# A change to a kernel

A Trainium2 kernel in raw Bass. Each change is traced through the code before it is run; then its result is given, and at the end why.

## The inputs

From the reference program:

~~~python
D_MODEL = 1024
BATCH = 1
SEQ = 128
DEPTH = 2
DEC_BATCH = 1
DEC_SEQ = 512
PAST_LEN = 128
GRID_W = 64
BLOCK = 128
A_HEADS = 8
A_KV_HEADS = 2
A_HEAD_DIM = 64
WINDOW = 128
B_HEADS = 4
B_DK = 128
B_DV = 128
CHUNK = 64
SHORT_CONV = 3
C_HEADS = 8
C_Q_LORA = 384
C_KV_LORA = 256
C_NOPE = 128
C_ROPE = 64
C_V = 128
D_FF = 2816
FFN_CONV = 3
ROPE_BASE = 10000.0
EPS = 1e-6
N_MOD = 6
A_Q = A_HEADS * A_HEAD_DIM
A_KV = A_KV_HEADS * A_HEAD_DIM
B_QK = B_HEADS * B_DK
B_VW = B_HEADS * B_DV
B_CONV_CH = 2 * B_QK + B_VW
EVEN_IN = A_Q + 2 * A_KV + B_CONV_CH + B_VW + 4 * B_HEADS
EVEN_OUT = A_Q + B_VW
ODD_IN = C_Q_LORA + C_KV_LORA + C_ROPE
kernel_name = "hybrid_diffusion_prefix_trunk_step"
~~~

The reference program's inputs, by name, type and shape:

~~~text
x_prompt: float32 [1, 128, 1024]
x_sample: float32 [1, 512, 1024]
cache_attn_k: float32 [1, 1, 128, 2, 64]
cache_attn_v: float32 [1, 1, 128, 2, 64]
state_delta_fwd: float32 [1, 1, 4, 128, 128]
state_delta_bwd: float32 [1, 1, 4, 128, 128]
cache_mla_ckv: float32 [1, 1, 128, 256]
cache_mla_kpe: float32 [1, 1, 128, 64]
c: float32 [1, 1024]
c_ctx: float32 [1024]
w_mod: float32 [2, 1024, 6144]
b_mod: float32 [2, 6144]
norm_pre: float32 [2, 2, 1024]
norm_post: float32 [2, 2, 1024]
ffn_w_up: float32 [2, 1024, 5632]
ffn_conv: float32 [2, 3, 5632]
ffn_w_down: float32 [2, 2816, 1024]
ev_w_in: float32 [1, 1024, 2832]
ev_conv: float32 [1, 3, 1536]
ev_a_log: float32 [1, 2, 4]
ev_dt_bias: float32 [1, 2, 4]
ev_sink: float32 [1, 8]
ev_out_norm: float32 [1, 128]
ev_w_out: float32 [1, 1024, 1024]
od_w_in: float32 [1, 1024, 704]
od_q_norm: float32 [1, 384]
od_kv_norm: float32 [1, 256]
od_w_q_up: float32 [1, 384, 1536]
od_w_kv_up: float32 [1, 256, 2048]
od_w_out: float32 [1, 1024, 1024]
~~~

## The kernel

This version passes the check below. Parts that the changes do not touch are left out, as marked.

~~~python
from contextlib import ExitStack
import numpy as np
import concourse.bass as bass
from concourse import mybir
ALU = mybir.AluOpType
ACT = mybir.ActivationFunctionType
AX_X = mybir.AxisListType.X
F32 = mybir.dt.float32
F32R = mybir.dt.float32r
P = 128
D = 1024
KD = D // P
PROMPT, SAMPLE, PAST = 128, 512, 128
P0, S0 = 1, 130
TW = 644
# ... lines 16 to 20 left out
A_HEADS, A_HD = 8, 64
A_Q, A_KV = 512, 128
B_HEADS = 4
C_HEADS, C_Q, C_KV, C_NOPE, C_ROPE, C_V = 8, 384, 256, 128, 64, 128
D_FF = 2816
FCH = D_FF // P
FH = FCH // 2
# ... lines 28 to 31 left out
V_C, V_PRE, V_POST, V_ECONV, V_QN, V_KVN, V_ON = 0, 16, 48, 80, 116, 119, 121
V_FCONV, V_BMOD = 128, 392
(C_ID, C_ONES, C_SWAP, C_TRIU, C_TRIL) = range(5)
C_AMASK, C_COS, C_SIN = 5, 9, 13
# ... lines 36 to 39 left out
N_CONST = C_LEVEL + LEVELS
# ... lines 41 to 81 left out
def build(nc, a, outs):
    BL = block_table()
    N0_EVEN_IN, N0_EVEN_OUT, N0_FFN0 = 0, 23, 31
# ... lines 85 to 93 left out
    def S(name):
        if name not in sems:
            sems[name] = stack.enter_context(nc.semaphore(name))
        return sems[name]
# ... lines 98 to 102 left out
        before = NORMS[:[name for name, _, _ in NORMS].index(tag)]
# ... lines 104 to 131 left out
    def place(name, shape, off, dt=F32):
        return nc.alloc_sbuf_tensor_at(name, [P] + shape, dt, offset=BASE + 4 * off)
# ... lines 134 to 136 left out
    R_F = region(KD * TW)
    R_RAW = region(2 * KMAX * P)
    R_W = region(4 * KMAX * P)
    R_CONST = region(17 * P)
# ... lines 141 to 146 left out
    R_T = region(6 * al(TW))
    R_A = region((NT + 3) * P + 16 + SAMPLE)
# ... lines 149 to 158 left out
    CT = place("consts", [N_CONST, P], R_CONST)
    VC = place("vec_cols", [512], R_VC)
    MOD = [place(f"mod{l}", [96], R_MOD + 96 * l) for l in range(2)]
# ... lines 162 to 176 left out
    MROW0 = place("mod_first_rows", [512], R_T + 1024)
    VR = [place(f"vec_rows{b}", [P], R_T + P * b) for b in range(4)]
# ... lines 179 to 185 left out
    KTOK = place("k_tok", [NT, 4, P], R_F)
    VTOK = place("v_tok", [NT, 4, P], R_F + NT * 4 * P)
    gate_at = [R_T + 5 * al(TW)]
    def gate(name, n):
        o = gate_at[0]
        gate_at[0] += al(n)
        assert gate_at[0] <= R_T + 6 * al(TW)
# ... lines 193 to 220 left out
    RB = [blocks(f"r_blocks{c}", R_T + 512 * c) for c in range(2)]
    DB = [blocks(f"a_blocks{c}", R_T + 512 * c + 256) for c in range(2)]
    KL = [hslot(f"k_state{c}", 9 * c + 8) for c in range(2)]
    ST = [hslot(f"state{c}", 18 + c) for c in range(2)]
    OD = place("o_delta", [4, TW], R_G + 14 * TW)
    MSLOTS = 4
    MW = [place(f"w_mod_raw{s}", [2 * D], R_RAW + s * 2 * D) for s in range(MSLOTS)]
    MROUNDS = 5
    MPARTS = KD * MROUNDS
# ... lines 230 to 236 stand in the diff
    CTXK = place("k_ctx_cols", [PAST], R_T + 1024)
    AV = place("v_attn_tok", [NT + 1, P], R_A)
    AKC = place("k_ctx_rows", [P], R_A + (NT + 1) * P)
    AKO = place("k_out_rows", [P], R_A + (NT + 2) * P)
    SNK = place("sink_b", [8], R_A + (NT + 3) * P)
    SNK8 = place("sink_scaled", [8], R_A + (NT + 3) * P + 8)
    ROTA = place("rotated_a", [SAMPLE], R_A + (NT + 3) * P + 16)
    ONSQ = [place(f"on_sq{s}", [TW], R_G + 6 * TW + s * al(TW)) for s in range(2)]
    ONRL = [place(f"on_rstd{s}", [TW], R_G + 6 * TW + (2 + s) * al(TW)) for s in range(2)]
# ... lines 246 to 265 left out
    CP = [place(f"c_probs{s}", [640], R_T + 640 * s) for s in range(2)]
    CPT = [place(f"c_probs_t{s}", [640], R_T + 1280 + 640 * s) for s in range(2)]
    CSM = place("c_small", [256], R_T + 2560)
    ROT = place("rotated", [512], R_T + 2816)
    PS = stack.enter_context(nc.psum_tensor("ps", [P, 8 * 512], F32))
    def bank(b, n=512, p=P):
        return PS[0:p, b * 512:b * 512 + n]
# ... lines 273 to 276 left out
    def const(c, n=1):
        return CT[:, c, :] if n == 1 else CT[:, c:c + n, :]
# ... lines 279 to 281 left out
    def before(n, by_vector):
        return sum((name in ("even_out", "down", "odd_out")) == by_vector for name, _ in BL[:n])
# ... lines 284 to 306 left out
    ATT = list(range(1, NT)) + [0]
    def att_local(t):
        return (128, 256) if t == 0 else (128 if t == 1 else 0, 384 if t == NT - 1 else 512)
    def att_tiles(t):
        if t == 0:
            return [(128, 0)]
        return ([(0, t - 1)] if t > 1 else []) + [(128, t), (256, NT)] + ([(384, t + 1)] if t < NT - 1 else [])
    def cols(m, s, odd):
        return m[:, :, :].rearrange("p h (b two s) -> p (h b) two s", two=2, s=s)[:, :, odd, :]
    BANK_A, BANK_B, BANK_C = (0, 3), (1, 4), (2, 5)
# ... lines 317 to 322 left out
    def compact1(k, off, b, h, s):
        c0 = k * 512 + off + 32 * h
        return PS[half(b), c0:c0 + 32].rearrange("p (b s) -> p b s", s=s)
    def level_const(k):
        return CT[:, C_LEVEL:, :].rearrange("p c n -> p (c n)")[:, B64 * k:B64 * k + B64].unsqueeze(1).broadcast_to([P, 4, B64])
    def b4(ap):
        return ap.rearrange("p (h c) -> p h c", c=B64)
    def per_head(m, g0):
        return m[:, g0:g0 + 4].unsqueeze(2).broadcast_to([P, 4, P])
    def mod_columns_of(i):
        return (i + 1) // 3, 2 * D * ((i + 1) % 3)
    ALLU = [(t, c + 4 * g2) for t in ATT for c in range(4) for g2 in range(2)]
    A_ROPE = (4, 0, 1, 2, 3)
    ON_AT = [4 + 8 * h for h in range(B_HEADS)]
    def on_head(u, step):
        return ON_AT.index(u - step) if u - step in ON_AT else None
    ODDU = [(h, t) for h in range(C_HEADS) for t in ATT]
    def c_turned(u):
        return sum(1 if t == 0 else 2 for _, t in ODDU[:u])
    def rope_bank(i):
        return 6 if i == 0 else 2 * (odd_blocks(2 * i)[2] % 2)
    def row(m, j):
        return m[:, j, :] if isinstance(j, int) else m[:, bass.ds(j, 1), :].rearrange("p o c -> p (o c)")
    def vcol(base, j):
        return VC[:, base + j:base + j + 1] if isinstance(j, int) else VC[:, bass.ds(j + base, 1)]
    def q4(ap):
        return ap.rearrange("p (h c) -> p h c", c=P)
    def gates(t):
# ... lines 351 to 364 stand in the diff
        act.wait_ge(S("c_pv"), u + 1)
        act.activation(Hh[:, h, TILES[t]:TILES[t] + P], COUT, ACT.Copy).then_inc(S("c_out_hi"), 1)
    with stack:
        block = stack.enter_context(nc.Block())
        @block.sync
        def _(sp):
            def raw_free(n):
                if not isinstance(n, int) or n >= 2:
                    sp.wait_ge(w_lo, n - 1)
            def load(n, src, slot=None, k=None):
# ... lines 375 to 377 left out
                sp.dma_start(RAW[slot][:, 0:k, 0:src.shape[-1]], src).then_inc(w_landed[slot], 16)
# ... lines 379 to 382 left out
            def rows(dst, r0, src):
                sp.dma_start(dst[r0:r0 + src.shape[0], :], src).then_inc(S("vec_landed"), 16)
            consts = a["consts"].rearrange("p (c n) -> p c n", n=P)
            sp.dma_start(CT[:, 0:C_LEVEL, :], consts[:, 0:C_LEVEL, :]).then_inc(S("consts_landed"), 16)
# ... lines 387 to 399 left out
            for t in range(NT):
                src = a["x_prompt"][0] if t == 0 else a["x_sample"][0, (t - 1) * P:t * P, :]
                sp.dma_start(XR[t][:, :], src).then_inc(S("x_landed"), 16)
# ... lines 403 to 405 left out
            for n in range(23):
                if n < E_AB:
                    load(n, ein_v[:, :, (6 + n) * P:(7 + n) * P])
                elif n == E_AB:
                    load(n, ein_v[:, :, 22 * P:22 * P + 16])
                    for dst, name in ((DTB, "ev_dt_bias"), (EAL, "ev_a_log")):
                        src = a[name][0].rearrange("(o d) h -> o (d h)", o=1).broadcast_to([P, 8])
                        sp.dma_start(dst[:, :], src).then_inc(S("side_landed"), 16)
# ... lines 414 to 418 left out
            sp.dma_start(CT[:, C_LEVEL:, :], consts[:, C_LEVEL:, :]).then_inc(S("consts_landed"), 16)
            sp.wait_ge(proj_done, N0_EVEN_IN + 23)
            for c, name in enumerate(("state_delta_fwd", "state_delta_bwd")):
                sp.dma_start(ST[c][:, :, :], a[name][0, 0].rearrange("h k v -> k h v")).then_inc(S("side_landed"), 16)
            sp.dma_start(AKC[:, :], a["cache_attn_k"][0, 0].rearrange("t g d -> t (g d)")).then_inc(S("attn_side_landed"), 16)
            sp.dma_start(AV[:, NT, :], a["cache_attn_v"][0, 0].rearrange("t g d -> t (g d)")).then_inc(S("attn_side_landed"), 16)
            sp.dma_start(SNK[:, :], a["ev_sink"].broadcast_to([P, 8])).then_inc(S("attn_side_landed"), 16)
            def mod_load(u):
                if u >= MSLOTS:
                    sp.wait_ge(S("mod_done"), KD + u - MSLOTS + 1)
# ... lines 429 to 437 left out
            sp.dma_start(new_v[0, 0].rearrange("t g d -> t (g d)"), AV[:, 0, :]).then_inc(S("out_written"), 16)
            sp.wait_ge(S("mod_done"), KD + MPARTS)
# ... lines 440 to 468 left out
            for h in range(C_HEADS):
                nr, nq, nk, nv = odd_blocks(h)
                c0 = h * (C_NOPE + C_ROPE)
                if h % 2 == 0:
                    c1 = c0 + C_NOPE
# ... lines 474 to 476 left out
                if h % 2 == 0:
                    raw_free(nv)
                    for x in range(2):
                        c1 = 2 * P * (h + x) + P
                        sp.dma_start(RAW[nv % 2][:, x:4:2, :], kvup_v[:, :, c1:c1 + P]).then_inc(w_landed[nv % 2], 16)
# ... lines 482 to 496 left out
        def _(pool):
# ... lines 498 to 505 left out
            pool.wait_ge(S("mod_done"), 4)
            zero_gaps(S("gpsimd_filled"), *H2)
            pool.wait_ge(S("x_turned"), 2 * NT)
            pool.wait_ge(S("mod_done"), KD)
# ... lines 510 to 517 left out
            for r in range(NT):
# ... lines 519 to 535 left out
                for c in range(2):
                    mask = CT[:, (C_TRIU, C_TRIL)[c]:(C_TRIU, C_TRIL)[c] + 1, :].broadcast_to([P, 4, P])
                    pool.tensor_tensor(DQ[c][:, :, :], DQ[c][:, :, :], mask, ALU.mult).then_inc(S("decay_masked"), 1)
# ... lines 539 to 569 left out
        def _(act):
            def hi(n, slot=None, k=None, landed=None):
                slot = n % 2 if slot is None else slot
                k = BL[n][1] if k is None else k
                act.wait_ge(w_landed[slot], landed_by(n) if landed is None else landed)
                if not isinstance(n, int) or n >= 2:
                    act.wait_ge(proj_done, n - 1)
                act.activation(WH[slot][:, 0:k, :], RAW[slot][:, 0:k, :], ACT.Copy).then_inc(w_hi, 1)
            def squares(tag, src, ready, count):
                for k in range(count):
# ... lines 580 to 582 left out
                    act.activation(SQ[k % 2][:, 0:TW], src(k), ACT.Square).then_inc(S("norm_sq"), 1)
# ... lines 584 to 586 left out
            def inverse_root(tag, features):
# ... lines 588 to 590 left out
                act.activation(RST[:, :], RST[:, :], ACT.Exp, scale=-0.5).then_inc(S("norm_rstd"), 1)
            def pre_norm(tag, l, i, ready, between=None):
# ... lines 593 to 601 left out
                for k in range(KD):
                    for q, c0, c1 in CONDS:
                        act.wait_ge(*of("scaled", tag, 2 * k + q + 1))
                        col = 2 * (3 * i * 8 + k) + q
                        act.activation(Hh[:, k, c0:c1], TN[k % 3][:, c0:c1], ACT.Identity,
                                       bias=MOD[l][:, col:col + 1]).then_inc(S("norm_hh"), 1)
# ... lines 608 to 621 left out
            act.activation(SCE[:, :], VC[:, 0:16], ACT.Exp, scale=-1.0).then_inc(S("exp_c"), 1)
            for t in range(NT):
                act.wait_ge(S("x_turned"), 2 * t + 1)
                act.activation(X[:, 0:4, TILES[t]:TILES[t] + P], bank(6).rearrange("p (k c) -> p k c", c=P),
                               ACT.Copy).then_inc(S("x_evac_a"), 1)
# ... lines 627 to 641 left out
            def l2_root(c):
# ... lines 643 to 645 left out
                act.activation(halves(RL[c % 2][:, :]), pair(4 + 2 * (c % 2)), ACT.Ln, bias=EPSC[:, 0:1]).then_inc(S("norm_ln"), 1)
                act.wait_ge(*of("ln", "l2", c + 1))
                act.activation(RL[c % 2][:, :], RL[c % 2][:, :], ACT.Exp, scale=-0.5).then_inc(S("norm_rstd"), 1)
                if c + 2 < 8:
                    l2_square(c + 2)
            def gate_exps():
# ... lines 652 to 654 left out
                act.activation(ZA[:, :], ZA[:, :], ACT.Exp, scale=-1.0).then_inc(S("gate_act"), 1)
                act.wait_ge(S("gate_act"), 2)
                act.activation(ZA[:, :], ZA[:, :], ACT.Ln, bias=1.0).then_inc(S("gate_act"), 1)
                act.activation(gates(BETA), abv(1), ACT.Exp, scale=-1.0).then_inc(S("gate_act"), 1)
                act.activation(EAL[:, :], EAL[:, :], ACT.Exp).then_inc(S("gate_act"), 1)
            def k_rows(t):
                act.wait_ge(S("kv_turned"), 2 * t + 1)
                act.activation(KTOK[:, t, :, :], q4(bank(4 + 2 * (t % 2))), ACT.Copy).then_inc(S("k_tok"), 1)
            for n in range(23):
# ... lines 664 to 667 left out
                if n < E_AB:
# ... lines 669 to 671 left out
                    act.activation(halves(U[n % 2][:, :]), pair(b), ACT.Copy).then_inc(S("e_u"), 1)
                    act.activation(halves(Y[n % 2][:, :]), pair(b), ACT.Copy,
                                   scale=VC[:, V_ECONV + 12 + n:V_ECONV + 13 + n]).then_inc(evac_a, 1)
                elif n == E_AB:
                    act.activation(halves(AB[0:16, :]), pair(b, p=16), ACT.Copy).then_inc(evac_a, 1)
                elif n < E_GATE:
                    act.activation(halves(QA[:, n - E_QA, :]), pair(b), ACT.Copy).then_inc(evac_a, 1)
# ... lines 679 to 692 left out
                if n == E_QA + 5:
                    act.wait_ge(S("decay_sums"), 1)
                    act.activation(EB[:, :], GC[:, :], ACT.Exp).then_inc(S("gate_exp"), 1)
                    act.activation(EK[:, :], GT[:, :], ACT.Exp).then_inc(S("gate_exp"), 1)
# ... lines 697 to 702 left out
            for r in range(NT):
                for c in range(2):
# ... lines 705 to 708 left out
                    act.activation(QG[c][:, :, :], q4(bank(BANK_B[c])), ACT.Exp).then_inc(S("eg"), 1)
                    act.wait_ge(*both("d_abs", c, r + 1))
                    act.activation(DQ[c][:, :, :], DQ[c][:, :, :], ACT.Exp, scale=-1.0).then_inc(S("d_exp"), 1)
# ... lines 712 to 718 left out
                def z_copy(lv):
                    for c in range(2):
                        act.wait_ge(*both("z_done", c, LEVELS * r + lv + 1))
                        rows = slice(0, P) if lv < LEVELS - 1 else half(c)
                        act.activation(ZS[c][rows, :, :], b4(PS[rows, BANK_A[c] * 512:BANK_A[c] * 512 + 256]), ACT.Copy
                                       ).then_inc(S("z_written"), 1)
                z_copy(1)
                for c in range(2):
                    t = tile_of(r, c)
                    g0 = 8 * t + 4 * c
                    for h in range(4):
                        last = act.activation(VB[c][:, h, :], VTOK[:, t, h, :], ACT.Copy, scale=BETA[:, g0 + h:g0 + h + 1])
                    last.then_inc(S("vb_ready"), 1)
                if r == 0:
                    act.wait_ge(S("va_turned"), 1)
                    act.activation(AV[:, 0:4, :], q4(bank(7)), ACT.Copy).then_inc(S("v_rows"), 1)
                for lv in range(2, LEVELS):
                    z_copy(lv)
                    if r == 0 and lv == 3:
                        act.wait_ge(S("va_turned"), 2)
                        act.activation(AV[:, 4, :], bank(7, P), ACT.Copy).then_inc(S("v_rows"), 1)
                for c in range(2):
# ... lines 741 to 743 left out
                    for b in range(2):
                        last = act.activation(RS[c][half(b), :, half(b)], RB[c][half(b), :, :], ACT.Copy)
                    last.then_inc(S("r_diagonal"), 1)
                if r < NT - 1:
                    for c in range(2):
                        act.wait_ge(*both("uw_done", c, r + 1))
                        act.activation(UU[c][:, :, :], q4(bank(BANK_A[c])), ACT.Copy).then_inc(S("u_written"), 1)
            def on_step(u):
                h = on_head(u, 0)
                if h is not None:
                    if h == 0:
                        for c in range(2):
                            act.wait_ge(*both("o_done", c, NT))
                        act.wait_ge(*filled("od_gaps"))
                    if h >= 2:
                        act.wait_ge(*of("stat", "on", 2 * (h - 1)))
                    act.activation(ONSQ[h % 2][:, :], OD[:, h, :], ACT.Square).then_inc(S("norm_sq"), 1)
                for hf in range(2):
                    cs = slice(hf * HW, hf * HW + HW)
                    h = on_head(u, 2 + 2 * hf)
                    if h is not None:
                        act.wait_ge(*of("stat", "on", 2 * h + hf + 1))
                        if h >= 2:
                            act.wait_ge(S("on_gated"), 2 * (h - 1))
                        act.activation(ONRL[h % 2][:, cs], bank(7, HW), ACT.Ln, scale=1.0 / P, bias=EPSC[:, 0:1]
                                       ).then_inc(S("norm_ln"), 1)
                    h = on_head(u, 3 + 2 * hf)
                    if h is not None:
                        act.wait_ge(*of("ln", "on", 2 * h + hf + 1))
                        act.activation(ONRL[h % 2][:, cs], ONRL[h % 2][:, cs], ACT.Exp, scale=-0.5).then_inc(S("norm_rstd"), 1)
                h = on_head(u, 8)
                if h is not None:
                    act.wait_ge(S("on_gated"), 2 * h + 2)
                    act.activation(Hh[:, 4 + h, :], OD[:, h, :], ACT.Copy).then_inc(S("on_hi"), 1)
            def att_out(i, sem):
# ... lines 779 to 804 stand in the diff
                for m in range(8):
                    act.wait_ge(proj_done, n0 + m + 1)
                    hi(n0 + m + 2)
                    f_chunk(tag, l, 0, m, m % 2, evacuated(n0 + m))
                rstd(tag, D)
            out_proj(N0_EVEN_OUT, "post00", 0)
            def ffn(l):
                for half in range(2):
                    n0 = N0_FFN[l] + half * (2 * FH + KD)
                    c0 = FH * (2 * l + half)
                    v0 = V_FCONV + (3 * l + 1) * 2 * FCH + half * FH
                    def body(j, ks):
                        c = c0 + j
                        for b in range(2):
# ... lines 819 to 821 left out
                            hi(n + 2, slot=slot, k=ks, landed=landed_by(n0 + b + 2) + 16 * j)
# ... lines 823 to 826 left out
                            act.activation(halves(U[b][:, :]), pair(2 * slot), ACT.Copy).then_inc(S("f_u"), 1)
                            act.activation(halves(Y[b][:, :]), pair(2 * slot), ACT.Copy, scale=vcol(v0 + b * FCH, j)
# ... lines 829 to 832 left out
                        act.activation(row(Gh, j)[:, 1:643], GP[:, 1:643], ACT.Copy).then_inc(S("g_hi_written"), 1)
# ... lines 834 to 841 left out
                    with act.Fori(0, KD // 2 - 1) as i:
                        for b in range(2):
                            act.wait_ge(proj_done, n1 + b + 1 + 2 * i)
                            hi(n1 + b + 2 + 2 * i, slot=(n1 + b) % 2, k=FH, landed=landed_by(n1 + b + 2) + 16 * i)
                            if half:
                                f_chunk(tag, l, 1, 2 * i + b, b, (evac_v, before(n1, True) + b + 1 + 2 * i))
                    for b in range(2):
                        n = n1 + KD - 2 + b
                        act.wait_ge(proj_done, n + 1)
                        if n + 2 < len(BL):
                            hi(n + 2)
# ... lines 853 to 860 left out
            act.activation(CKV[:, :, 0:PAST], bank(6, 256).rearrange("p (k c) -> p k c", c=P), ACT.Copy).then_inc(S("c_ctx"), 1)
            act.activation(KPT[:, 0:PAST], PS[:, 6 * 512 + 256:6 * 512 + 384], ACT.Copy).then_inc(S("c_ctx"), 1)
            for m in range(6):
# ... lines 864 to 867 left out
                act.activation(halves(dst), pair(2 * (n % 2)), ACT.Copy).then_inc(evac_a, 1)
                if m == 2:
                    squares("cq", lambda k: CQ[:, k, :], lambda k: act.wait_ge(*evacuated(N0_ODD_IN + k)), 3)
                    rstd("cq", C_Q)
                    for k in range(3):
                        act.wait_ge(S("cq_scaled"), k + 1)
                        act.activation(CQh[:, k, :], CQ[:, k, :], ACT.Copy).then_inc(S("cq_hi"), 1)
# ... lines 875 to 878 left out
            for k in range(2):
                act.wait_ge(S("ckv_scaled"), k + 1)
                act.activation(CKh[:, k, :], CKV[:, k, :], ACT.Copy).then_inc(S("ckv_hi"), 1)
            def head_evac(h):
# ... lines 883 to 892 left out
                for n, dst, src in todo:
# ... lines 894 to 898 left out
                    act.activation(dst, src, ACT.Copy).then_inc(evac_a, 1)
            def odd_turned_copy(u):
# ... lines 901 to 904 left out
                if t != 0:
                    act.wait_ge(S("c_turned"), c_turned(u) + 1)
                    act.activation(CPT[s][:, 512:640], PS[:, CTP + 512:CTP + 640], ACT.Copy).then_inc(S("c_pt7"), 1)
                act.wait_ge(S("c_turned"), c_turned(u + 1))
                w = P if t == 0 else 512
                act.activation(CPT[s][:, 0:w], PS[:, CTP:CTP + w], ACT.Copy).then_inc(S("c_pt"), 1)
            head_evac(0)
            for u, (h, t) in enumerate(ODDU):
# ... lines 913 to 919 left out
                act.activation(CP[s][:, 0:w], PS[:, CSC:CSC + w], ACT.Exp, bias=CSM[:, 64 + u:65 + u],
                               scale=(C_NOPE + C_ROPE) ** -0.5, accum_out=CSM[:, 128 + u:129 + u]).then_inc(S("c_exp"), 1)
# ... lines 922 to 931 left out
            for t in range(NT):
                act.wait_ge(S("y_turned"), 2 * t + 1)
                act.activation(XR[t][:, 0:512], bank(6), ACT.Copy).then_inc(S("y_rows_a"), 1)
        @block.vector
        def _(dve):
            steps = {}
            def step(ins, signal="dve_step"):
                steps[signal] = steps.get(signal, 0) + 1
                ins.then_inc(S(signal), 1)
                dve.wait_ge(S(signal), steps[signal])
            def w_rest(n, slot=None, k=None):
                slot = n % 2 if slot is None else slot
                k = BL[n][1] if k is None else k
                dve.wait_ge(w_hi, n + 1)
                dve.tensor_tensor(WL[slot][:, 0:k, :], RAW[slot][:, 0:k, :], WH[slot][:, 0:k, :].bitcast(F32),
                                  ALU.subtract).then_inc(w_lo, 1)
            def sums(tag, count):
                for k in range(count):
# ... lines 950 to 952 left out
                    else:
                        dve.wait_ge(*of("sum", tag, k))
                        dve.tensor_tensor(ACC[:, :], ACC[:, :], SQ[k % 2][:, :], ALU.add).then_inc(S("norm_sum"), 1)
            def pre_norm(tag, l, i):
# ... lines 957 to 964 left out
                for k in range(KD):
                    if k >= 3:
                        dve.wait_ge(*h_ready(tag, k - 3))
                    for q, c0, c1 in CONDS:
                        dve.scalar_tensor_tensor(TN[k % 3][:, c0:c1], X[:, k, c0:c1], PA[l][i][:, 2 * k + q:2 * k + q + 1],
                                                 RST[:, c0:c1], ALU.mult, ALU.mult).then_inc(S("norm_scaled"), 1)
# ... lines 971 to 973 left out
            def post_norm(tag):
                dve.wait_ge(*of("rstd", tag, 1))
                for k in range(KD + 1):
                    if k < KD:
# ... lines 978 to 980 left out
                        dve.tensor_tensor(TN[k % 2][:, :], F[:, k, :], RST[:, :], ALU.mult).then_inc(S("norm_delta"), 1)
                    if k >= 1:
                        dve.wait_ge(*of("delta", tag, k))
                        dve.tensor_tensor(X[:, k - 1, :], X[:, k - 1, :], TN[(k - 1) % 2][:, :], ALU.add).then_inc(S("norm_x"), 1)
# ... lines 985 to 990 left out
            def gains(l, i, part, signal="dve_step"):
                dst, vec, op = ((PA, V_PRE, ALU.add), (PG, V_POST, ALU.mult))[part - 1]
                m0 = 2 * 8 * (3 * i + part)
                v0 = vec + (2 * l + i) * 8
                step(dve.scalar_tensor_tensor(
                    dst[l][i][:, :].rearrange("p (k q) -> p k q", q=2),
                    MOD[l][:, m0:m0 + 16].rearrange("p (k q) -> p k q", q=2), 1.0,
                    VC[:, v0:v0 + 8].unsqueeze(2).broadcast_to([P, 8, 2]), op, ALU.mult), signal)
# ... lines 999 to 1002 left out
            dve.tensor_copy(VC[:, 0:122], bank(4, 122)).then_inc(S("vec_cols"), 1)
# ... lines 1004 to 1010 left out
            for t in range(NT):
                dve.wait_ge(S("x_turned"), 2 * t + 2)
                dve.tensor_copy(X[:, 4:8, TILES[t]:TILES[t] + P], q4(bank(7))).then_inc(S("x_evac_v"), 1)
            dve.wait_ge(*filled("eps"))
            dve.wait_ge(S("mod_done"), KD)
            dve.tensor_copy(MROW0[:, :], bank(0)).then_inc(S("mod_rows"), 1)
# ... lines 1017 to 1022 left out
            for c in range(12):
# ... lines 1024 to 1027 left out
                dve.scalar_tensor_tensor(y[:, 1:643], u[:, 0:642], VC[:, V_ECONV + c:V_ECONV + c + 1], y[:, 1:643],
                                         ALU.mult, ALU.add).then_inc(S("e_conv"), 1)
                dve.wait_ge(S("e_conv"), 2 * c + 1)
                dve.scalar_tensor_tensor(y[:, 1:643], u[:, 2:644], VC[:, V_ECONV + 24 + c:V_ECONV + 25 + c], y[:, 1:643],
                                         ALU.mult, ALU.add).then_inc(S("e_conv"), 1)
# ... lines 1033 to 1049 left out
            for c in range(8):
# ... lines 1051 to 1053 left out
                dve.scalar_tensor_tensor(QKV[:, c, 1:643], QKV[:, c, 1:643], P ** -0.5 if c < 4 else 1.0,
                                         [ACC, RST][c % 2][:, 1:643], ALU.mult, ALU.mult).then_inc(S("l2_done"), 1)
# ... lines 1056 to 1064 left out
            for t in range(NT):
# ... lines 1066 to 1068 left out
                dve.tensor_copy(VTOK[:, t, :, :], q4(bank(5 + 2 * (t % 2)))).then_inc(S("v_tok"), 1)
            ident4 = level_const(L_ID)
            def mod_rows(i):
                dve.wait_ge(S("mod_done"), KD * (i + 2))
                dve.tensor_copy(MROW[:, :], bank(6)).then_inc(S("mod_rows"), 1)
# ... lines 1074 to 1077 left out
            def rope_a(r, part):
# ... lines 1079 to 1086 left out
                else:
                    dve.wait_ge(S("a_rotated"), r + 1)
                    dve.wait_ge(S("a_cosine"), r + 1)
                    dve.tensor_tensor(dst, dst, ROTA[:, :], ALU.add).then_inc(S("a_roped"), 1)
# ... lines 1091 to 1094 left out
            for r in range(NT):
                n0, t0 = LEVELS * r, (LEVELS - 1) * r
                for c in range(2):
# ... lines 1098 to 1101 left out
                    dve.tensor_tensor(DQ[c][:, :, :], q4(bank(BANK_B[c])), per_head(GC, g0), ALU.subtract).then_inc(S("d_args"), 1)
# ... lines 1103 to 1114 left out
                for c in range(2):
                    dve.wait_ge(*both("level_ready", c, n0 + 1))
                    dve.tensor_tensor(TB[c][:, :, :], BS[c][0][:, :, :], ident4, ALU.add).then_inc(S("t_written"), 1)
                    dve.wait_ge(*both("z_done", c, n0 + 1))
                    dve.tensor_tensor(RB[c][:, :, :], b4(bank(BANK_A[c], 256)), ident4, ALU.add).then_inc(S("r_written"), 1)
                for lv in range(1, LEVELS - 1):
# ... lines 1121 to 1147 left out
                    if r == 1 and lv == 3:
                        dve.wait_ge(S("attn_side_landed"), 48)
                        dve.tensor_scalar(SNK8[:, :], SNK[:, :], A_HD ** 0.5, None, ALU.mult).then_inc(S("k_attn"), 1)
# ... lines 1151 to 1159 left out
                for c in range(2):
                    dve.wait_ge(*both("uw_done", c, r + 1))
                    if r < NT - 1:
                        dve.tensor_copy(WT[c][:, :, :], q4(bank(BANK_C[c]))).then_inc(S("w_written"), 1)
                for c in range(2):
                    if r < NT - 1:
                        dve.wait_ge(*both("ws_done", c, r + 1))
                        dve.wait_ge(*both("u_written", c, r + 1))
                        dve.tensor_tensor(VB[c][:, :, :], UU[c][:, :, :], q4(bank(BANK_B[c])), ALU.subtract).then_inc(S("v_new"), 1)
                    else:
                        dve.tensor_copy(VB[c][:, :, :], q4(bank(BANK_A[c]))).then_inc(S("v_new"), 1)
                for c in range(2):
# ... lines 1172 to 1174 left out
                    if r < NT - 1:
                        for h in range(4):
                            q0 = BANK_A[c] * 512 + P * h
                            last = dve.scalar_tensor_tensor(ST[c][:, h, :], ST[c][:, h, :], ELC[c][:, h:h + 1],
                                                            PS[:, q0:q0 + P], ALU.mult, ALU.add)
                        last.then_inc(S("state_done"), 1)
                    else:
                        dve.tensor_copy(ST[c][:, :, :], q4(bank(BANK_A[c]))).then_inc(S("state_done"), 1)
                    dst = OD[:, :, T0:T0 + P]
                    first = r < 2 or (r == NT - 1 and c == 0)
                    if first:
                        dve.tensor_copy(dst, q4(bank(BANK_C[c]))).then_inc(S("o_done"), 1)
                    else:
# ... lines 1188 to 1191 left out
                        dve.tensor_tensor(dst, dst, q4(bank(BANK_C[c])), ALU.add).then_inc(S("o_done"), 1)
            def on_step(u):
                h = on_head(u, 6)
                if h is not None:
                    dve.wait_ge(*of("rstd", "on", 2 * h + 2))
                    dve.scalar_tensor_tensor(OD[:, h, :], OD[:, h, :], VC[:, V_ON:V_ON + 1], ONRL[h % 2][:, :],
                                             ALU.mult, ALU.mult).then_inc(S("on_gated"), 1)
                h = on_head(u, 7)
                if h is not None:
                    dve.wait_ge(S("on_gated"), 2 * h + 1)
                    dve.tensor_tensor(OD[:, h, :], OD[:, h, :], SG[:, h, :], ALU.mult).then_inc(S("on_gated"), 1)
                h = on_head(u, 9)
                if h is not None:
                    if h == 2:
                        dve.wait_ge(S("state_out"), 32)
                    dve.wait_ge(S("on_hi"), h + 1)
                    dve.tensor_tensor(Hl[:, 4 + h, :], OD[:, h, :], Hh[:, 4 + h, :].bitcast(F32), ALU.subtract
                                      ).then_inc(S("on_lo"), 1)
            def rope(dst, b, turned, n):
                dve.wait_ge(turned, n)
# ... lines 1212 to 1261 stand in the diff
                dve.wait_ge(sem, value + m - b)
                sem, value = of("sum", tag, b)
                dve.wait_ge(sem, value + m - b)
                dve.tensor_tensor(ACC[:, :], ACC[:, :], SQ[b][:, :], ALU.add).then_inc(S("norm_sum"), 1)
            def out_evac(n0, tag):
                step(dve.memset(ACC[:, :], 0.0))
                for m in range(8):
                    dve.wait_ge(proj_done, n0 + m + 1)
                    dve.tensor_copy(halves(F[:, m, :]), pair(2 * ((n0 + m) % 2))).then_inc(evac_v, 1)
                    w_rest(n0 + m + 2)
                    add_square(tag, m, m % 2)
            def ffn(l):
                for half in range(2):
                    n0 = N0_FFN[l] + half * (2 * FH + KD)
                    c0 = FH * (2 * l + half)
                    v0 = V_FCONV + 3 * l * 2 * FCH + half * FH
                    def body(j, ks):
                        c = c0 + j
                        for b in range(2):
                            w_rest(n0 + 2 + b + 2 * j, slot=(n0 + b) % 2, k=ks)
                            dve.wait_ge(evac_a, before(n0, False) + b + 1 + 2 * j)
                            y, u = Y[b], U[b]
                            dve.scalar_tensor_tensor(y[:, 1:643], u[:, 0:642], vcol(v0 + b * FCH, j), y[:, 1:643],
                                                     ALU.mult, ALU.add).then_inc(S(f"f_conv{b}"), 1)
                            dve.wait_ge(S(f"f_conv{b}"), 2 * c + 1)
                            last = dve.scalar_tensor_tensor(y[:, 1:643], u[:, 2:644], vcol(v0 + b * FCH + 4 * FCH, j), y[:, 1:643],
                                                            ALU.mult, ALU.add)
# ... lines 1289 to 1293 left out
                        dve.tensor_tensor(GP[:, 1:643], SILU_A[:, 1:643], Y[1][:, 1:643], ALU.mult).then_inc(S("f_gated"), 1)
# ... lines 1295 to 1302 left out
                    if half == 1:
                        dve.wait_ge(evac_v, before(n1, True))
                        dve.wait_ge(S("g_lo_written"), FH * (2 * l + half + 1))
                        step(dve.memset(ACC[:, :], 0.0))
                    def down(i, last):
                        for b in range(2):
# ... lines 1309 to 1314 left out
                            else:
                                dve.tensor_tensor(halves(row(F, m)), pair(2 * slot), halves(row(F, m)), ALU.add
# ... lines 1317 to 1346 left out
            for k in range(2):
                dve.scalar_tensor_tensor(CKV[:, k, PAST:KW], CKV[:, k, PAST:KW], VC[:, V_KVN + k:V_KVN + k + 1], RST[:, :],
                                         ALU.mult, ALU.mult).then_inc(S("ckv_scaled"), 1)
# ... lines 1350 to 1353 left out
            dve.tensor_copy(CROW[:, :, :], bank(6, 256).rearrange("p (k c) -> p k c", c=P)).then_inc(S("c_out_rows"), 1)
# ... lines 1355 to 1372 left out
            for u, (h, t) in enumerate(ODDU):
# ... lines 1374 to 1382 left out
                dve.tensor_scalar(CP[s][:, 0:w], CP[s][:, 0:w], CSM[:, 192 + u:193 + u], None, ALU.mult).then_inc(S("c_normed"), 1)
# ... lines 1384 to 1397 left out
            for t in range(NT):
                dve.wait_ge(S("y_turned"), 2 * t + 2)
                dve.tensor_copy(XR[t][:, 512:1024], bank(7)).then_inc(S("y_rows_v"), 1)
        @block.tensor
        def _(pe):
# ... lines 1403 to 1422 left out
            def stat(sem, src, b=4):
# ... lines 1424 to 1465 left out
            def turn(out, src, rows=P):
                return pe.transpose(out, src, IDENT[0:rows, 0:rows])
# ... lines 1468 to 1545 left out
            def mod_piece(r, k):
# ... lines 1547 to 1556 left out
                if r == 0 and k == 3:
# ... lines 1558 to 1561 left out
                    turn(hb(7, 2), QA[:, 4, P0:P0 + P]).then_inc(S("va_turned"), 1)
# ... lines 1563 to 1683 left out
            pe.wait_ge(S("a_roped"), 5)
            def on_stat(u):
                for hf in range(2):
                    h = on_head(u, 1 + 2 * hf)
                    if h is not None:
                        pe.wait_ge(*of("sq", "on", h + 1))
                        if h == 0 and hf == 0:
                            pe.wait_ge(S("mod_cols"), MROUNDS + 1)
                        else:
# ... lines 1693 to 1747 stand in the diff
            pe.wait_ge(S("on_lo"), B_HEADS)
            pe.wait_ge(*filled("o_attn_gaps"))
            for m in range(8):
                proj(N0_EVEN_OUT + m, H)
            def ffn(l, tag):
                pe.wait_ge(*filled(f"h_gaps{l}"))
                pe.wait_ge(*filled(f"g_edges{l}"))
                for half in range(2):
                    n0 = N0_FFN[l] + half * (2 * FH + KD)
# ... lines 1757 to 1774 left out
            for k in range(2):
                turn(hb(6, k), CROW[:, k, :])
            turn(hb(6, 2), KROW[:, :]).then_inc(S("c_ctx_turned"), 1)
# ... lines 1778 to 1784 left out
            pe.matmul(bank(7), const(C_SWAP), KPT[:, PAST + S0:PAST + S0 + SAMPLE], start=True, stop=True).then_inc(S("k_swapped"), 1)
            pe.wait_ge(S("c_ctx"), 2)
            pe.wait_ge(S("ckv_scaled"), 2)
            for k in range(2):
                turn(hb(6, k), CKV[:, k, PAST + P0:PAST + P0 + P])
            turn(hb(6, 2), KPT[:, PAST + P0:PAST + P0 + P]).then_inc(S("c_out_turned"), 1)
            def head_proj(h):
# ... lines 1792 to 1810 left out
                for kt_tile in range(NT + 1):
                    k0 = 0 if kt_tile == NT else PAST + TILES[kt_tile]
                    q0 = 1024 * slot + 2 * P * kt_tile if kt_tile < 4 else 1024 * (1 - slot) + 2 * P * (kt_tile - 4)
# ... lines 1814 to 1816 left out
            def rope_swap(i):
                nr, _, _, nv = odd_blocks(2 * i)
# ... lines 1819 to 1821 left out
                pe.matmul(bank(rope_bank(i)), const(C_SWAP), QPE[i % 2][:, S0:S0 + SAMPLE], start=True, stop=True).then_inc(S("q_swapped"), 1)
# ... lines 1823 to 1849 left out
            def c_values(u, ahead):
# ... lines 1851 to 1856 left out
                tiles = [(0, 0)] if t == 0 else [(x, 1 + x) for x in range(4)] + [(4, NT)]
# ... lines 1858 to 1896 left out
def kernel(**inputs):
# ... lines 1898 to 1902 left out
    ins = {name: nc.dram_tensor(f"in_{name}", v.shape, mybir.dt.from_np(v.dtype), kind="ExternalInput").ap()
# ... lines 1904 to 1908 left out
~~~

## The check

Each version is built for the chip and then run in the instruction-level simulator with its race detector on. The run must end, and the outputs must be finite and agree with the reference within bounds. A version can fail by a data race, a semaphore race, a deadlock, NaN or inf, wrong values, a read of memory that it has not written, or a refusal by the build. The simulator fills memory that was never written with NaN and refuses most reads of bytes that still belong to an earlier tile.

## Change 1, to the kernel above

~~~diff
--- before.py
+++ after.py
@@ -230,7 +230,7 @@
     MROW = place("mod_rows", [512], R_T + 4 * al(TW))
     SM = [place(f"scores{s}", [512], R_F + 1024 + 512 * s) for s in range(2)]
     PR = [place(f"probs{s}", [512], R_F + 2048 + 512 * s) for s in range(2)]
-    PT = [place(f"probs_t{s}", [512], R_F + 3072 + 512 * s) for s in range(2)]
+    PT2 = [place(f"probs_t{s}", [2, 512], o) for s, o in enumerate((R_F + 3072, R_T + 1152))]
     ASM = place("attn_small", [256], R_F + 4096)
     OA = [place(f"o_attn{s}", [512], R_F + 512 * s) for s in range(2)]
     KW = PAST + TW
@@ -351,14 +351,15 @@
         return t[:, :].rearrange("p (t d h) -> p t d h", d=2, h=4)
     def abv(kind):
         return ABC[:, :].rearrange("p (t d k h) -> p t d k h", d=2, k=2, h=4)[:, :, :, kind, :]
-    def att_copy_a(act, u):
-        t, h = ALLU[u]
-        c0, c1 = att_local(t)
-        act.wait_ge(S("a_turned"), u + 1)
-        if u >= 2:
-            act.wait_ge(S("a_pv"), u - 1)
-        act.activation(PT[u % 2][:, c0:c1], PS[:, 1024 + 512 * (u % 2) + c0:1024 + 512 * (u % 2) + c1], ACT.Copy
-                       ).then_inc(S("a_pt"), 1)
+    ALLP = ALLU[0::2]
+    NP = len(ALLP)
+    def att_copy_a(act, p):
+        c0, c1 = att_local(ALLP[p][0])
+        act.wait_ge(S("a_turned"), p + 1)
+        if p >= 2:
+            act.wait_ge(S("a_pv"), p - 1)
+        src = PS[:, 1024:2048].rearrange("p (g c) -> p g c", g=2)
+        act.activation(PT2[p % 2][:, :, c0:c1], src[:, :, c0:c1], ACT.Copy).then_inc(S("a_pt"), 1)
     CSC, CTP, COUT = 4 * 512, 6 * 512, PS[:, 7 * 512 + 256:7 * 512 + 384]
     def odd_out_hi(act, u):
         h, t = ODDU[u]
@@ -779,26 +780,28 @@
                 t = ATT[i]
                 act.wait_ge(S("oa_turned"), i + 1)
                 act.activation(Hh[:, 0:4, TILES[t]:TILES[t] + P], q4(bank(6)), ACT.Copy).then_inc(S(sem), 1)
-            for u, (t, h) in enumerate(ALLU):
-                s = u % 2
+            for p, (t, c) in enumerate(ALLP):
                 c0, c1 = att_local(t)
-                act.wait_ge(S("a_max"), u + 1)
-                if u >= 2:
-                    act.wait_ge(S("a_turned"), u - 1)
-                act.activation(PR[s][:, c0:c1], SM[s][:, c0:c1], ACT.Exp, bias=ASM[:, 64 + u:65 + u],
-                               scale=A_HD ** -0.5, accum_out=ASM[:, 128 + u:129 + u]).then_inc(S("a_exp"), 1)
-                act.activation(ASM[:, 192 + u:193 + u], SNK[:, h:h + 1], ACT.Exp, bias=ASM[:, 64 + u:65 + u]
-                               ).then_inc(S("a_sink"), 1)
-                if u >= 1:
-                    att_copy_a(act, u - 1)
-                if u in (2, 3):
-                    if u == 2:
-                        act.wait_ge(S("mod_done"), KD + MPARTS)
-                    hi(N0_EVEN_OUT + u - 2)
-                on_step(u)
-                if u % 8 == 3 and t != ATT[0]:
+                act.wait_ge(S("a_max"), p + 1)
+                if p:
+                    act.wait_ge(S("a_turned"), p)
+                for s in range(2):
+                    u = 2 * p + s
+                    act.activation(PR[s][:, c0:c1], SM[s][:, c0:c1], ACT.Exp, bias=ASM[:, 64 + u:65 + u],
+                                   scale=A_HD ** -0.5, accum_out=ASM[:, 128 + u:129 + u]).then_inc(S("a_exp"), 1)
+                act.wait_ge(S("a_sink_below"), p + 1)
+                act.activation(ASM[:, 192 + 2 * p:194 + 2 * p], ASM[:, 192 + 2 * p:194 + 2 * p], ACT.Exp).then_inc(S("a_sink"), 1)
+                if p:
+                    att_copy_a(act, p - 1)
+                if p == 1:
+                    act.wait_ge(S("mod_done"), KD + MPARTS)
+                    hi(N0_EVEN_OUT)
+                    hi(N0_EVEN_OUT + 1)
+                on_step(2 * p)
+                on_step(2 * p + 1)
+                if p % 4 == 1 and t != ATT[0]:
                     att_out(ATT.index(t) - 1, "oa_hi")
-            att_copy_a(act, len(ALLU) - 1)
+            att_copy_a(act, NP - 1)
             att_out(NT - 1, "oa_hi")
             def out_proj(n0, tag, l):
                 act.preload_act_table_set("natural_log_exp_and_others")
@@ -1212,50 +1215,57 @@
                 step(dve.tensor_tensor(ROT[:, :], bank(b), CT[:, C_SIN:C_SIN + 4, :].rearrange("p a b -> p (a b)"), ALU.mult))
                 step(dve.tensor_tensor(dst, dst, CT[:, C_COS:C_COS + 4, :].rearrange("p a b -> p (a b)"), ALU.mult))
                 return dve.tensor_tensor(dst, dst, ROT[:, :], ALU.add)
-            def att_scale(u):
-                t, h = ALLU[u]
+            def att_scale(p):
+                t, c = ALLP[p]
                 i = ATT.index(t)
-                dve.wait_ge(S("a_sink"), u + 1)
-                step(dve.tensor_tensor(ASM[:, u:u + 1], ASM[:, 128 + u:129 + u], ASM[:, 192 + u:193 + u], ALU.add))
-                step(dve.reciprocal(ASM[:, u:u + 1], ASM[:, u:u + 1]))
-                dve.wait_ge(S("a_pv"), u + 1)
-                if u % 8 == 0 and i >= 2:
+                u = 2 * p
+                dve.wait_ge(S("a_sink"), p + 1)
+                step(dve.tensor_tensor(ASM[:, u:u + 2], ASM[:, 128 + u:130 + u], ASM[:, 192 + u:194 + u], ALU.add))
+                step(dve.reciprocal(ASM[:, u:u + 2], ASM[:, u:u + 2]))
+                dve.wait_ge(S("a_pv"), p + 1)
+                if p % 4 == 0 and i >= 2:
                     dve.wait_ge(S("oa_turned"), i - 1)
-                q0 = (4 + u % 2) * 512 + 64 * h
-                dve.tensor_scalar(OA[i % 2][:, 64 * h:64 * h + 64], PS[:, q0:q0 + 64], ASM[:, u:u + 1], None, ALU.mult
-                                  ).then_inc(S("oa_scaled"), 1)
+                out = OA[i % 2][:, :].rearrange("p (g c d) -> p c g d", g=2, d=A_HD)[:, c]
+                dve.tensor_tensor(out, bank(4 + p % 2, P).rearrange("p (g d) -> p g d", g=2),
+                                  ASM[:, u:u + 2].unsqueeze(2).broadcast_to([P, 2, A_HD]), ALU.mult).then_inc(S("oa_scaled"), 1)
             def att_lo(i):
                 t = ATT[i]
                 dve.wait_ge(S("oa_hi"), i + 1)
                 dve.tensor_tensor(Hl[:, 0:4, TILES[t]:TILES[t] + P], q4(bank(6)),
                                   Hh[:, 0:4, TILES[t]:TILES[t] + P].bitcast(F32), ALU.subtract).then_inc(S("oa_lo"), 1)
-            for u, (t, h) in enumerate(ALLU):
-                s = u % 2
+            for p, (t, c) in enumerate(ALLP):
                 c0, c1 = att_local(t)
-                dve.wait_ge(S("a_scores"), u + 1)
-                if u >= 2:
-                    dve.wait_ge(S("a_exp"), u - 1)
-                dve.tensor_tensor_reduce(SM[s][:, c0:c1], PS[:, 512 * s + c0:512 * s + c1],
-                                         CT[:, C_AMASK:C_AMASK + 4, :].rearrange("p a b -> p (a b)")[:, c0:c1],
-                                         1.0, SNK8[:, h:h + 1], ALU.add, ALU.max, ASM[:, u:u + 1]).then_inc(S("a_rowmax"), 1)
-                dve.wait_ge(S("a_rowmax"), u + 1)
-                dve.tensor_scalar(ASM[:, 64 + u:65 + u], ASM[:, u:u + 1], -A_HD ** -0.5, None, ALU.mult).then_inc(S("a_max"), 1)
-                if u >= 2:
-                    att_scale(u - 2)
-                if u % 8 == 4 and t != ATT[0]:
+                dve.wait_ge(S("a_scores"), p + 1)
+                for s in range(2):
+                    u, h = 2 * p + s, c + 4 * s
+                    if p:
+                        dve.wait_ge(S("a_exp"), u - 1)
+                    dve.tensor_tensor_reduce(SM[s][:, c0:c1], PS[:, 512 * s + c0:512 * s + c1],
+                                             CT[:, C_AMASK:C_AMASK + 4, :].rearrange("p a b -> p (a b)")[:, c0:c1],
+                                             1.0, SNK8[:, h:h + 1], ALU.add, ALU.max, ASM[:, u:u + 1]).then_inc(S("a_rowmax"), 1)
+                u = 2 * p
+                dve.wait_ge(S("a_rowmax"), u + 2)
+                dve.tensor_scalar(ASM[:, 64 + u:66 + u], ASM[:, u:u + 2], -A_HD ** -0.5, None, ALU.mult).then_inc(S("a_max"), 1)
+                dve.wait_ge(S("a_max"), p + 1)
+                dve.tensor_tensor(ASM[:, 192 + u:194 + u], ASM[:, 64 + u:66 + u],
+                                  SNK[:, :].rearrange("p (g c) -> p c g", g=2)[:, c], ALU.add).then_inc(S("a_sink_below"), 1)
+                if p >= 2:
+                    att_scale(p - 2)
+                if p % 4 == 2 and t != ATT[0]:
                     att_lo(ATT.index(t) - 1)
-                if u == 0:
+                if p == 0:
                     mod_rows(MROUNDS - 1)
-                if u == 3:
+                if p == 1:
                     mod_out(MROUNDS - 1)
-                if u in (3, 4):
-                    w_rest(N0_EVEN_OUT + u - 3)
-                if 5 <= u < 12:
-                    i = u - 4
-                    gains(i // 4, i // 2 % 2, 1 + i % 2)
+                    w_rest(N0_EVEN_OUT)
+                    w_rest(N0_EVEN_OUT + 1)
+                if p == 2:
+                    for i in range(1, 8):
+                        gains(i // 4, i // 2 % 2, 1 + i % 2)
                 on_step(u)
-            att_scale(len(ALLU) - 2)
-            att_scale(len(ALLU) - 1)
+                on_step(u + 1)
+            att_scale(NP - 2)
+            att_scale(NP - 1)
             att_lo(NT - 1)
             def add_square(tag, m, b):
                 sem, value = of("sq", tag, b + 1)
@@ -1693,55 +1703,57 @@
                             pe.wait_ge(*of("ln", "on", 2 * h + hf))
                         pe.matmul(bank(7, HW), ONES, ONSQ[h % 2][:, hf * HW:hf * HW + HW], start=True, stop=True
                                   ).then_inc(S("norm_stat"), 1)
-            def att_scores(u):
-                t, h = ALLU[u]
-                if u >= 2:
-                    pe.wait_ge(S("a_rowmax"), u)
+            def att_scores(p):
+                t, h = ALLP[p]
+                if p:
+                    pe.wait_ge(S("a_rowmax"), 2 * p)
                 for c, kt_tile in att_tiles(t):
                     for g2 in range(2):
                         kt = CTXK[half(g2), :] if kt_tile == NT else QA[half(g2), 4, TILES[kt_tile]:TILES[kt_tile] + P]
                         last = pe.matmul(PS[:, 512 * g2 + c:512 * g2 + c + P], QA[half(g2), h, TILES[t]:TILES[t] + P], kt,
                                          start=True, stop=True)
-                last.then_inc(S("a_scores"), 2)
-            def att_turn(u):
-                t, h = ALLU[u]
-                pe.wait_ge(S("a_exp"), u + 1)
-                if u >= 2:
-                    pe.wait_ge(S("a_pt"), u - 1)
-                for c, _ in att_tiles(t):
-                    last = turn(PS[:, 1024 + 512 * (u % 2) + c:1024 + 512 * (u % 2) + c + P], PR[u % 2][:, c:c + P])
+                last.then_inc(S("a_scores"), 1)
+            def att_turn(p):
+                t, _ = ALLP[p]
+                if p:
+                    pe.wait_ge(S("a_pt"), p)
+                for s in range(2):
+                    pe.wait_ge(S("a_exp"), 2 * p + s + 1)
+                    for c, _ in att_tiles(t):
+                        last = turn(PS[:, 1024 + 512 * s + c:1024 + 512 * s + c + P], PR[s][:, c:c + P])
                 last.then_inc(S("a_turned"), 1)
-            def att_values(u):
-                t, h = ALLU[u]
-                i = ATT.index(t)
-                pe.wait_ge(S("a_pt"), u + 1)
-                if u >= 2:
-                    pe.wait_ge(S("oa_scaled"), u - 1)
-                out = PS[:, (4 + u % 2) * 512 + 64 * h:(4 + u % 2) * 512 + 64 * h + 64]
+            def att_values(p):
+                t, _ = ALLP[p]
+                pe.wait_ge(S("a_pt"), p + 1)
+                if p >= 2:
+                    pe.wait_ge(S("oa_scaled"), p - 1)
                 tiles = att_tiles(t)
-                for x, (c, kt_tile) in enumerate(tiles):
-                    last = pe.matmul(out, PT[u % 2][:, c:c + P], AV[:, kt_tile, 64 * (h // 4):64 * (h // 4) + 64],
-                                     start=(x == 0), stop=(x == len(tiles) - 1))
+                for s in range(2):
+                    out = PS[:, (4 + p % 2) * 512 + 64 * s:(4 + p % 2) * 512 + 64 * s + 64]
+                    for x, (c, kt_tile) in enumerate(tiles):
+                        last = pe.matmul(out, PT2[p % 2][:, s, c:c + P], AV[:, kt_tile, 64 * s:64 * s + 64],
+                                         start=(x == 0), stop=(x == len(tiles) - 1))
                 last.then_inc(S("a_pv"), 1)
             def att_out(i):
-                pe.wait_ge(S("oa_scaled"), 8 * (i + 1))
+                pe.wait_ge(S("oa_scaled"), 4 * (i + 1))
                 if i:
                     pe.wait_ge(S("oa_lo"), i)
                 for k in range(4):
                     last = turn(hb(6, k), OA[i % 2][:, P * k:P * k + P])
                 last.then_inc(S("oa_turned"), 1)
-            for u in range(len(ALLU) + 2):
-                if u < len(ALLU) and u % 2 == 0:
-                    att_scores(u)
-                if 1 <= u <= len(ALLU):
-                    att_turn(u - 1)
-                if u >= 2:
-                    att_values(u - 2)
-                if u == 1:
+            for p in range(NP + 2):
+                if p < NP:
+                    att_scores(p)
+                if 1 <= p <= NP:
+                    att_turn(p - 1)
+                if p >= 2:
+                    att_values(p - 2)
+                if p == 0:
                     mod_turn(MROUNDS + 1, MROW, 7)
-                on_stat(u)
-                if u % 8 == 3 and u > 8:
-                    att_out(u // 8 - 1)
+                on_stat(2 * p)
+                on_stat(2 * p + 1)
+                if p % 4 == 1 and p > 4:
+                    att_out(p // 4 - 1)
             att_out(NT - 1)
             pe.wait_ge(S("oa_hi"), NT)
             pe.wait_ge(S("oa_lo"), NT)
~~~

### Trace

1. The diff, hunk by hunk.
 - Placement: `PT` (two [512] buffers) becomes `PT2`, two [2,512] buffers at `R_F + 3072` and `R_T + 1152`.
 - Helper: `ALLP = ALLU[0::2]`, `NP`, and `att_copy_a(act, p)`, which copies banks 2 and 3 in one activation. Semaphores `a_turned`, `a_pv`, `a_pt`.
 - ACT loop: per pair, two Exps, one two-column sink Exp behind the new `a_sink_below`, `hi` twice at p=1, `on_step` twice, `att_out` at `p % 4 == 1`.
 - DVE: `att_scale(p)` on two columns reading bank `4 + p % 2`; pair loop with `a_scores`, `a_rowmax`, `a_max`, `a_sink_below`, `oa_scaled`; moved `mod_rows`, `mod_out`, `w_rest`, `gains`.
 - PE: `att_scores` (banks 0, 1), `att_turn` (banks 2, 3), `att_values` (bank 4 or 5), `att_out` (bank 6), and the loop over `range(NP + 2)`.

2. Sizes. `ALLU` has 5 tiles × 4 × 2 = 40 entries: `ATT` is `range(1, NT)` plus 0, with one prompt tile and four sample tiles, so NT=5. `ALLP` keeps the g2=0 entries, so NP=20 and h equals c. Tile index i = p // 4. `PT2[0]` covers R_F+3072..4096 and ends where `ASM` starts. `PT2[1]` covers R_T+1152..2176, above `CTXK` (R_T+1024..1152) and below `MROW` (R_T+4·al(TW), at least 2576). Earlier tenants of that R_T span stand partly in left-out lines, so they are not settled here.

3. Scores and row max. Can PE overwrite banks 0 and 1 too early? `att_scores(p)` waits `a_rowmax` ≥ 2p, the count after both reductions of pair p-1. DVE waits `a_scores` ≥ p+1, incremented once on the last matmul; matmuls complete in program order. p=0: no wait, count 1. p=19: waits 38, count 20. `SM[s]`: DVE waits `a_exp` ≥ u-1 with u=2p+s, and the Exp of u-2 is increment u-1. Closed.

4. Sink. The old form was exp(SNK + bias). Now DVE writes `ASM[192+u..]` = bias + SNK, with `SNK` rearranged `"p (g c) -> p c g"` and index c, giving heads c and c+4. ACT waits `a_sink_below` ≥ p+1 and exponentiates in place. DVE waits `a_max` before it reads columns 64+u. The Trainium skill's VectorE page says the DRAIN does not protect a same-engine read-after-write; the waits on `a_rowmax` and `a_max` cover both. Closed.

5. Turn and copy. `att_turn(p)` waits `a_pt` ≥ p, so banks 2 and 3 have been read for p-1, and `a_exp` ≥ 2p+s+1. ACT waits `a_turned` ≥ p before rewriting `PR`. `att_copy_a(p)` waits `a_turned` ≥ p+1 and `a_pv` ≥ p-1, so `PT2[p%2]` is free of pair p-2. The columns c0:c1 match the tiles: t=1 gives 128..512 with tiles at 128, 256, 384; t=0 gives 128..256 with one tile. No unwritten column is read.

6. Values. Two groups share one bank in disjoint columns 0..64 and 64..128. Does the second group's start spoil the first? By the Trainium skill's PSUM page, `first_mm` clears bits, not data, and the s=0 group is complete when s=1 starts. Bank `4+p%2` waits `oa_scaled` ≥ p-1, which is `att_scale(p-2)`. The `OA` view `"p (g c d) -> p c g d"` puts head c+4g at 64(4g+c). The broadcast scale is in SBUF, so only one tensor input comes from PSUM. Legal and right.

7. Could the paired `on_step` calls deadlock? `ON_AT` is 4, 12, 20, 28, all even. For h=0: ACT squares at p=2; PE `on_stat(5)` at p=2 waits on it; ACT Ln at p=3 (u=6); PE `on_stat(7)` at p=3 waits for that Ln; ACT at p=4 finishes; DVE gates at p=5 (u=10, 11); ACT copies at p=6 (u=12); DVE `on_step(13)` at p=6 waits `on_hi` 1. ACT reaches u=12 needing only `a_max` 7, `a_sink_below` 7, `a_turned` 6 and `a_pv` 4, all issued ahead of the blocking points. No cycle. The last is 28+9=37, within 39.

8. Mod and weights. PE at p=0 does `mod_turn` from `MROW`, filled by DVE `mod_rows` at p=0, which needs only `a_scores` 1 and earlier mod pieces. ACT `hi` at p=1 comes after `att_copy_a(0)`, whose `a_turned` 1 comes from PE at p=1; DVE `w_rest` follows. `gains` at p=2 comes after `mod_out` at p=1. No cycle in the printed lines.

9. `att_out` across the loop. Middle trip p=5: PE `att_out(0)` waits `oa_scaled` 4, produced by DVE `att_scale(3)` at p=5, after PE `att_values(3)` at p=5. ACT at p=5 waits `oa_turned` 1, and DVE at p=6 does `att_lo(0)`. Then p=9, 13, 17 give indices 1, 2, 3. Does the condition fire again in the two tail trips? The loop is `for p in range(NP + 2)`, so p=20 and p=21 also run. At p=21, `p % 4 == 1 and p > 4` holds (21 = 5·4+1) and nothing bounds it by NP. The call is `att_out(21 // 4 - 1)` = `att_out(4)`. The old loop ran u to 41 with `u % 8 == 3`: 11, 19, 27, 35; the next would be 43, so it never fired in its tail.

10. After the loop stands the unchanged `att_out(NT - 1)`, again `att_out(4)`. The first call waits `oa_scaled` ≥ 20 and `oa_lo` ≥ 4, writes bank 6 with four transposes and brings `oa_turned` to 5. The second call has the same two waits, both already met, so PE starts four more transposes into bank 6 at once and raises `oa_turned` to 6. PE's waits on `oa_hi` ≥ NT and `oa_lo` ≥ NT come only after it.

11. Who reads bank 6 then? ACT after its loop: `att_out(NT - 1, "oa_hi")` waits `oa_turned` ≥ 5, which the first call satisfies, and reads `q4(bank(6))`. DVE `att_lo(4)` waits `oa_hi` ≥ 5 and also reads bank 6. Does anything order the second transposes with those reads? `oa_lo` ≥ 4 speaks of tile index 3 only, and no reader waits for `oa_turned` 6. So a PE write and an ACT read of the same PSUM bank and partitions are unordered. The data rewritten would be identical, yet the Trainium skill's PSUM page describes a TensorE write against a ScalarE read in one bank × quadrant as a collision, and the bytes overlap too.

12. Weighing. Pair waits, buffer parities and the norm interleave close. The duplicated `att_out(4)` is fixed by the loop bounds and happens on every build; the missing order is visible in printed lines. It does not hang, because its waits are already met, and it would leave the same numbers. The unseen former tenants of R_T+1152 are a lesser doubt. The forecast is a data race on PSUM bank 6 at the end of attention.

Verdict before the run: it fails with a data race (chance of passing: 4 in 100).

### Result

The version failed with a data race.

~~~text
PsumBankConflict: PSUM bank conflict (core 0): Activation READ(ps) and the earlier PE WRITE(ps) both use PSUM bank 6, partitions 0-31, and nothing orders them: the earlier instruction is PE instruction #3544 and engine Activation is only synchronized with PE instructions through #3540.
Prior Instruction I-10781 :  PE Matmult out=[dt.float32@ps_set+3456:[[4096, 128], [1, 128]]] in=[dt.float32@consts_61_set:[[3200, 128], [1, 128]], dt.float32@o_attn0_172_set+384:[[512, 128], [1, 128]]] start_tensor_calc=True stop_tensor_calc=True is_transpose=True tile_size=(128, 128) tile_position=(0, 0)  update:S[oa_turned]++1
Current Instruction I-1841 : ACT Activation wait:S[oa_turned]>=5 out=[dt.float32r@h_hi_50_set+1:[[5152, 128], [644, 4], [1, 128]]] in=[dt.float32@ps_set+3072:[[4096, 128], [1, 512]], 0, 1, 0] func=ActivationFunctionType.Copy  update:S[oa_hi]++1
~~~

## Trying a fix

Steps 9 to 11 found it. ps_set+3456 is bank 6 plus 384, the fourth turn of att_out(4). PE #3540 ends the call at p=21; #3544 ends the repeat after the loop. Activation's oa_turned>=5 covers only #3540, so the loop's call must stop at NP.

~~~diff
--- before.py
+++ after.py
@@ -1753,5 +1753,5 @@
                 on_stat(2 * p)
                 on_stat(2 * p + 1)
-                if p % 4 == 1 and p > 4:
+                if p % 4 == 1 and 4 < p < NP:
                     att_out(p // 4 - 1)
             att_out(NT - 1)
~~~

The loop now calls att_out at p=5, 9, 13 and 17, for indices 0 to 3, and the call after the loop makes index 4 once. oa_turned ends at 5, the count ACT waits for, so its read and DVE's att_lo(4) follow the only write. No wait asks for 6 in the printed lines. The remaining risk is a later reuse of PT2's span in R_T, which out_proj's waits on proj_done likely order. Chance of passing: 92 in 100.

The patched version passed the check.

The run confirms that the loop's fifth call was the only fault the check could find; the patched version was not run on a chip. The patch cures the fault and gives up nothing of the change. The ACT and DVE loops over `ALLP` have no tail trips, so they need no such bound. The forecast's "which out_proj's waits on proj_done likely order" rests on left-out lines; the check found no fault there.

## Why change 1 failed

The deciding rule is on the PSUM page of the Trainium skill: a TensorE write and a ScalarE read of one bank × quadrant must be ordered. If they overlap on a chip, the page gives `PSUM_COLLISION` and wrong read data. That overlap was not run.

Before the change, `u % 8 == 3` fired at 11, 19, 27 and 35. Its next value, 43, lay beyond the last u, 41, so the loop's tail made no call.

The trace in hindsight. The forecast was right, and by the real cause. Step 9 decided it with the tail trip p = 21; steps 10 and 11 supplied the counts and the missing order.

Step 7 is false in "needing only `a_max` 7, `a_sink_below` 7, `a_turned` 6 and `a_pv` 4". At p = 5 ACT also runs `att_out(0, "oa_hi")`, which waits for `oa_turned` 1, and the norm steps and `mod_done` add waits. The conclusion of no cycle survives.

Step 12 is false in "it would leave the same numbers" as far as a chip goes. The values rewritten are equal, but the PSUM page says that a colliding read mostly returns wrong data.

Step 2's doubt about earlier tenants of `R_T + 1152` rested on left-out lines. The patched version keeps that placement and passed, so the check finds no fault there.

To carry over. When a pipelined loop is re-indexed from single units to pairs and keeps its drain trips, evaluate every modulo condition on the drain trips too. Check that a call repeated after the loop is not already made there, since a consumer waiting for the first call's count does not cover the second.
